# A change to a kernel

A Trainium2 kernel in raw Bass. Each change is traced through the code before it is run; then its result is given, and at the end why.

## The inputs

From the reference program:

~~~python
D_MODEL = 1024
BATCH = 1
SEQ = 512
DEPTH = 1
CHUNK = 64
N_META = 16
Q_BLOCK = 128
HEAD_DIM = 64
ROPE_DIM = HEAD_DIM // 4
ROPE_THETA = 500000.0
SB_HEADS = 8
DSA_HEADS = 8
KV_LATENT = 128
NOPE_DIM = HEAD_DIM - ROPE_DIM
IDX_HEADS = 8
IDX_DIM = 64
TOPK_MAX = 256
N_GROUPS = 4
EXP_PER_GROUP = 8
N_EXPERTS = N_GROUPS * EXP_PER_GROUP
TOP_E = 2
D_EXPERT = 512
EXPERT_BLOCK = 128
NORM_EPS = 1e-6
SB_W = SB_HEADS * HEAD_DIM
DSA_W = DSA_HEADS * HEAD_DIM
SPLITS = (SB_W, SB_W, SB_W, DSA_W, KV_LATENT, ROPE_DIM, IDX_HEADS * IDX_DIM, IDX_DIM, IDX_HEADS, D_MODEL, D_MODEL)
IN_WIDTH = 3 * SB_W + DSA_W + KV_LATENT + ROPE_DIM + IDX_HEADS * IDX_DIM + IDX_DIM + IDX_HEADS + 2 * D_MODEL
D_MIX = D_MODEL
CONV_CH = D_MIX // 2
CONV_GROUPS = 8
CONV_K = 3
N_HEADS = 8
N_KV_HEADS = 2
ATTN_WIDTH = N_HEADS * HEAD_DIM
KV_WIDTH = N_KV_HEADS * HEAD_DIM
IN_WIDTH_2 = 3 * CONV_CH + ATTN_WIDTH + 2 * KV_WIDTH
WINDOW = 128
BLOCK = 128
N_BUCKETS = 32
MAX_DISTANCE = 128
def setup_inputs(seed=0):
    out = dict(first_inputs(seed))
    for name, value in second_inputs(seed + 1).items():
        if name != "x":
            out[name + "_2"] = value
    return out
def setup_inputs(seed=0):
    import zlib
    import numpy as np
    out = dict(_drawn_inputs(seed))
    spreads = {}
    factors = {'b_group': 2.943,
     'b_router': 2.982,
     'q_norm_g_2': 4.786,
     'k_norm_g_2': 4.656,
     'sinks_2': 200.0}
    for name, (base, spread) in spreads.items():
        noise = np.random.default_rng([zlib.crc32(name.encode()), seed]).standard_normal(out[name].shape)
        drawn = base * np.exp(spread * noise) if base else spread * noise
        out[name] = jnp.asarray(drawn.astype(out[name].dtype))
    for name, factor in factors.items():
        out[name] = (out[name] * factor).astype(out[name].dtype)
    return out
~~~

## The kernel

This version passes the check below. Parts that the changes do not touch are left out, as marked.

~~~python
import numpy as np
import concourse.bass as bass
from concourse import mybir
from concourse.alu_op_type import AluOpType as ALU
from contextlib import ExitStack
from functools import partial
F32 = mybir.dt.float32
F32R = mybir.dt.float32r
U32 = mybir.dt.uint32
I32 = mybir.dt.int32
F16 = mybir.dt.float16
ACT = mybir.ActivationFunctionType
# ... lines 13 to 20 left out
        self.sem, self.by, self.n, self.at, self.total = sem, by, 0, {}, None
# ... lines 22 to 40 left out
    def then_inc(self, sem, value):
        return self
# ... lines 43 to 47 left out
    def wait_ge(self, sem, value):
        if value > self.seen.get(id(sem), 0):
            self.seen[id(sem)] = value
            if not self.counting:
                self.eng.wait_ge(sem, value)
# ... lines 53 to 88 left out
ARENA = 53200
RING = 4096
O_TEMP = 16384
# ... lines 92 to 103 left out
class Stage:
    def __init__(self, counter, name, engines):
        has = engines.split()
        self.pe = counter(name + "_pe") if "pe" in has else None
        self.ac = counter(name + "_act") if "ac" in has else None
        self.dv = counter(name + "_dve") if "dv" in has else None
        self.po = counter(name + "_pool") if "po" in has else None
# ... lines 111 to 120 left out
def build(nc, A, ctx):
    with nc.sbuf_tensor("arena", [128, ARENA], F32) as AR:
# ... lines 123 to 131 left out
    def alias(off, words):
        if (off, words) not in names:
            with ExitStack() as before:
                if off:
                    before.enter_context(nc.sbuf_tensor(f"before_{off}_{words}", [128, off], F32))
                with nc.sbuf_tensor(f"rounded_{off}_{words}", [128, words], F32R) as r:
# ... lines 138 to 141 left out
    def at(off, n):
        return AR[:, off:off + n]
    def at3(off, a, b):
        return AR[:, off:off + a * b].rearrange("p (a b) -> p a b", a=a)
    def short(off, n):
        return AR[:, off:off + n // 2].bitcast(F16)
# ... lines 148 to 171 left out
    o = O_TEMP
# ... lines 173 to 194 left out
    SQ = at3(O_TEMP + 8 * TK, 8, TK)
# ... lines 196 to 210 left out
    d_index_rows, d_query_rows = dma_counter("index_rows"), dma_counter("query_rows")
# ... lines 212 to 214 left out
        sp.dma_start(out=at(off, src.shape[1] if len(src.shape) == 2 else 4096), in_=src).then_inc(*ring[slot](*name))
    FULL, XONLY = halves(TK), [(0, T)]
    def inputs_sp(sp):
        sp.dma_start(out=MT, in_=A["metaT"]).then_inc(*d_gain())
        sp.dma_start(out=VEC, in_=A["vec"]).then_inc(*d_gain())
# ... lines 220 to 222 left out
        sp.dma_start(out=at(0, 1024), in_=A["wp1"][0][:, 0:1024]).then_inc(*d_block())
        sp.dma_start(out=CST[:, 0:C_ONE], in_=A["cst"][:, 0:C_ONE]).then_inc(*d_in())
        sp.dma_start(out=CST[:, C_NEG:C_N], in_=A["cst"][:, C_NEG:C_N]).then_inc(*d_in())
        sp.dma_start(out=at(1024, 3072), in_=A["wp1"][0][:, 1024:4096]).then_inc(*ring[0]("wp1", 0))
        fetch(sp, 1, RING, A["wp1"][1], "wp1", 1)
        sp.dma_start(out=COS, in_=A["cos"]).then_inc(*d_tab())
        sp.dma_start(out=SIN, in_=A["sin"]).then_inc(*d_tab())
        sp.dma_start(out=WUK, in_=A["wukT"]).then_inc(*d_tab())
        sp.dma_start(out=WUV, in_=A["wuv"]).then_inc(*d_tab())
# ... lines 232 to 258 left out
    def norm1_dv(dv):
# ... lines 260 to 265 left out
        for k in range(8):
            dv.wait_ge(*N1.ac["upper", k])
            dv.scalar_tensor_tensor(u_part(k, 1), XT[:, k, :], gain(k), u_part(k, 0).bitcast(F32), ALU.mult, ALU.subtract).then_inc(
                *N1.dv("lower", k))
# ... lines 270 to 307 left out
    def proj_sp(sp):
        sp.wait_ge(*P.dv["split", 3])
        fetch(sp, 0, 0, A["wp1"][2], "wp1", 2)
        sp.wait_ge(*P.dv["split", 7])
        fetch(sp, 1, RING, A["wp1"][3], "wp1", 3)
        sp.wait_ge(*P.dv["split", 11])
# ... lines 314 to 317 left out
        sp.wait_ge(*P.dv["split", 15])
# ... lines 319 to 322 left out
        sp.wait_ge(*P.dv["split", 17])
# ... lines 324 to 330 left out
        sp.dma_start(out=KID[64:128, :], in_=KIX[0:64, :]).then_inc(*d_rot())
# ... lines 332 to 340 left out
    def split_upper(ac, i):
        raw, there = proj_raw(i)
        ac.wait_ge(*there)
        if i >= 3:
            ac.wait_ge(*P.pe["chunk", i - 3])
        ac.activation(parts(WSP1[i % 3], 8)[:, 0], raw, ACT.Copy).then_inc(*P.ac("split", i))
    def split_lower(dv, i):
        raw, there = proj_raw(i)
        v = parts(WSP1[i % 3], 8)
        dv.wait_ge(*there)
        dv.wait_ge(*P.ac["split", i])
        dv.tensor_tensor(v[:, 1], raw, v[:, 0].bitcast(F32), ALU.subtract).then_inc(*P.dv("split", i))
    def proj_pe(pe):
# ... lines 354 to 358 left out
        def project(j, b, hs, base):
            pe.wait_ge(*P.dv["split", j])
            claim(*range(b, b + len(hs)))
            w = parts(WSP1[j % 3], 8)
            for i, (a, n) in enumerate(hs):
                for k in range(8):
                    pe.wait_ge(*N1.dv["lower", k])
# ... lines 366 to 496 left out
            dv.tensor_tensor(t2, PS[:, b, :], si, ALU.mult).then_inc(*P.dv(name, "read"))
# ... lines 498 to 594 left out
    U_LO = [alias(O_TEMP + 2 * TK * y, 2 * TK)[:, :].rearrange("p (k t) -> p k t", k=2)[:, :, META:TK] for y in range(4)]
# ... lines 596 to 611 left out
    def gate_lower(po, i):
        for half in range(2):
            po.wait_ge(*D.ac["upper", i, half])
            po.tensor_tensor(gate_lo(i, half), gate_raw(i, half), GATE_HI[i % 3][half].bitcast(F32), ALU.subtract).then_inc(
                *D.po("lower", i, half))
# ... lines 617 to 693 left out
        ac.activation(e, e, ACT.Exp, scale=-1.0).then_inc(*S.ac())
        ac.wait_ge(*S.ac.now())
        ac.activation(e, e, ACT.Ln, bias=1.0).then_inc(*S.ac(*name))
# ... lines 697 to 742 left out
    def stick_dv(dv):
        for h in range(8):
# ... lines 745 to 752 left out
            if h in (1, 2, 3, 4):
                y = h - 1
                dv.wait_ge(*S.ac["u", y])
                dv.tensor_tensor(U_LO[y], UT[:, 2 * y:2 * y + 2, META:TK],
                                 U_HI[y].bitcast(F32), ALU.subtract).then_inc(*S.dv("u", y))
# ... lines 758 to 766 left out
        po.affine_select(out=x, in_=x, pattern=[[1, 128]], compare_op=ALU.is_gt, fill=0.0,
                         base=0, channel_multiplier=-1).then_inc(*S.po(*name))
# ... lines 769 to 781 left out
    OLAT = at3(O_TEMP + 8 * TK, 8, T)
    YB = QI
    o_va = O_TEMP + 8 * TK + 4 * TK + 4 * T
# ... lines 785 to 805 left out
        sp.dma_start(out=XT[:, :, META:TK], in_=A["xT"].rearrange("(k p) t -> p k t", p=128)).then_inc(*d_x2())
        wait_all(sp, D)
    def sparse_pe(pe):
# ... lines 809 to 814 left out
        def gate():
# ... lines 816 to 818 left out
            for k in range(8):
                pe.wait_ge(*D.po["lower", i, k // 4])
# ... lines 821 to 826 left out
        def index(n):
            nk, np_, w = keys_of(n)
            for j in range(4):
                for i in range(np_):
                    for x in range(2):
                        p0, b = 64 * x, 2 * x + i
                        claim(b)
                        ins = pe.matmul(PS[:, b, 0:w], QI[p0:p0 + 64, j, 128 * n:128 * n + 128],
                                        (KID if x else KIX)[p0:p0 + 64, i * w:i * w + w], True, True)
                        if i == np_ - 1:
                            ins.then_inc(*D.pe("index", n, 2 * j + x))
                        bank[b] = D.ac["index", n, 2 * j + x]
# ... lines 839 to 869 left out
        index(0)
        gate()
        gate()
        for n in range(4):
            if n < 3:
                index(n + 1)
# ... lines 876 to 889 left out
    def sparse_ac(ac):
# ... lines 891 to 898 left out
        def index(n):
            nk, np_, w = keys_of(n)
            for h in range(8):
                b = 2 * (h % 2)
                if n or h > 1:
                    ac.wait_ge(*(D.dv["score", n, h - 2] if h > 1 else D.dv["score", n - 1, h + 6]))
                ac.wait_ge(*D.pe["index", n, h])
                ac.activation(RS[h % 2][:, 0:nk].rearrange("p (a b) -> p a b", a=np_), PS[:, b:b + np_, 0:w], ACT.Relu).then_inc(
                    *D.ac("index", n, h))
        gate_upper(ac, 1)
        index(0)
# ... lines 910 to 912 left out
        before = None
        for n in range(4):
            nk, _, _ = keys_of(n)
            if n < 3:
                index(n + 1)
# ... lines 918 to 945 left out
    def sparse_dv(dv):
# ... lines 947 to 949 left out
        def scores(n):
            sc = SCM[n % 2]
            for h in range(8):
                dv.wait_ge(*D.ac["index", n, h])
# ... lines 954 to 981 left out
        before = None
# ... lines 983 to 1016 left out
    def sparse_po(po):
        made = [1]
        def lower(count):
# ... lines 1020 to 1023 left out
        lower(16)
        wait_all(po, D)
    U = Stage(counter, "up", "pe ac dv")
    o = O_TEMP + 8 * TK
    ZT = [at3(o + 1024 * i, 2, T) for i in range(2)]; o += 2048
    YR = [[alias(x + 2048 * i, 2048) for i in range(2)] for x in (O_TEMP, o)]; o += 4096
# ... lines 1030 to 1032 left out
    assert o_qi + 4 * T + 4096 <= O_TEMP + 21904
# ... lines 1034 to 1045 left out
    def rows_lower(dv, x, i):
        v = parts(YR[x][i], 2)
        dv.wait_ge(*U.ac["y", x, i])
        dv.tensor_tensor(v[:, 1], Y2[x][:, 2 * i:2 * i + 2, :], v[:, 0].bitcast(F32), ALU.subtract).then_inc(*U.dv("y", x, i))
    def split_up(ac, i):
        raw, there, kk = up_raw(i)
        ac.wait_ge(*there)
# ... lines 1053 to 1055 left out
    def split_rest(dv, i):
        raw, there, kk = up_raw(i)
        v = parts(WSPU[i % 4], kk)
        dv.wait_ge(*there)
        dv.wait_ge(*U.ac["w", i])
        dv.tensor_tensor(v[:, 1], raw, v[:, 0].bitcast(F32), ALU.subtract).then_inc(*U.dv("w", i))
# ... lines 1062 to 1064 left out
        sp.dma_start(out=WGR[:, :, 0:36], in_=A["wgr"].rearrange("p (k e) -> p k e", k=8)).then_inc(*d_rt())
        sp.dma_start(out=BGR, in_=A["bgr"]).then_inc(*d_rt())
        sp.dma_start(out=SNK, in_=A["snk"]).then_inc(*d_rt())
        sp.dma_start(out=RB8[0:32, :], in_=A["relb"]).then_inc(*d_rt())
        sp.dma_start(out=HOT[0:32, :], in_=A["hot"]).then_inc(*d_rt())
        sp.dma_start(out=GFF, in_=A["gffn"]).then_inc(*d_rt())
# ... lines 1071 to 1144 left out
    def up_dv(dv):
# ... lines 1146 to 1152 left out
        for m in range(4):
# ... lines 1154 to 1167 left out
            dv.tensor_tensor(v[:, 1], ZT[m % 2], v[:, 0].bitcast(F32), ALU.subtract).then_inc(*U.dv("zr", m))
# ... lines 1169 to 1181 left out
    o = O_TEMP + 2 * RING
# ... lines 1183 to 1238 left out
    PLACES = [(5, O_TEMP + RING), (4, O_TEMP), (1, RING), (7, o_free), (0, 0), (2, 2 * RING), (3, 3 * RING), (6, o_w2x), (8, o_utok)]
# ... lines 1240 to 1245 left out
        sp.dma_start(out=at(off, 4096), in_=A[MATS[i % 3]][i // 3].rearrange(ROWS_IN[i % 3], p=128)).then_inc(
            *ring[s]("expert", i))
# ... lines 1248 to 1268 left out
    def route_pe(pe):
# ... lines 1270 to 1296 left out
        ins.then_inc(*R.pe("index"))
# ... lines 1298 to 1325 left out
    def route_dv(dv):
# ... lines 1327 to 1388 left out
        dv.tensor_tensor(XD, XP, XD, ALU.subtract).then_inc(*R.dv())
# ... lines 1390 to 1405 left out
        dv.tensor_tensor(RBASE, rows, RTM, ALU.subtract).then_inc(*R.dv())
# ... lines 1407 to 1414 left out
        dv.wait_ge(*R.pe["index"])
# ... lines 1416 to 1422 left out
        for i in range(2):
            dv.tensor_copy(XI[64 * i:64 * i + 64, :].bitcast(U32), FILL[64 * i:64 * i + 64, i:32:2]).then_inc(
                *(R.dv("index") if i else R.dv()))
# ... lines 1426 to 1428 left out
        dv.tensor_copy(YI.bitcast(U32), FILL[:, NS:2 * NS]).then_inc(*R.dv("y index"))
# ... lines 1430 to 1433 left out
        dv.tensor_tensor(GF, EV[:, :, 1], EV[:, :, 0], ALU.subtract).then_inc(*R.dv("gap"))
# ... lines 1435 to 1453 left out
        po.indirect_dma_start(out=XR[g % 2], out_offset=None, in_=xu,
                              in_offset=bass.IndirectOffsetOnAxis(ap=XI[:, g:g + 1].bitcast(U32), axis=0),
                              bounds_check=T - 1, oob_is_err=False).then_inc(*d_x[g % 2]("x", g))
    def store_y(po, s, x, inc):
        po.indirect_dma_start(out=yb, out_offset=bass.IndirectOffsetOnAxis(ap=YI[:, s:s + 1].bitcast(U32), axis=0),
                              in_=YS[x], in_offset=None, bounds_check=4 * T + 127, oob_is_err=False).then_inc(*inc)
    def route_po(po):
# ... lines 1461 to 1466 left out
        po.wait_ge(*R.dv["index"])
# ... lines 1468 to 1748 left out
        sp.dma_start(out=rs, in_=RSC).then_inc(*d_bias("rs"))
# ... lines 1750 to 1759 left out
    o = O_TEMP
# ... lines 1761 to 1770 left out
    assert o >= O_TEMP + 16384
    BI = at3(o, 8, 256); o += 2048
    RSC = AR[0:8, o:o + 384]; o += 384
# ... lines 1774 to 1842 left out
    def final_dv(dv, ahead):
        def own():
            dv.wait_ge(*FN.dv.now())
        def rest(k):
            v = parts(HNR[k // 2], 2)
            dv.wait_ge(*F.ac["hn", k])
            dv.scalar_tensor_tensor(v[:, 1, k % 2, :], HNF[:, k, :], MOD[:, k:k + 1], v[:, 0, k % 2, :].bitcast(F32),
                                    ALU.add, ALU.subtract).then_inc(*F.dv("hn", k))
# ... lines 1851 to 1891 left out
    def splits_ac(ac):
        made = [0]
        def ahead(j):
            while made[0] < min(j, 26):
                i = made[0]
                made[0] += 1
                raw, there = mix_raw(i)
                ac.wait_ge(*there)
# ... lines 1900 to 1903 left out
    def splits_dv(dv):
        made = [0]
        def ahead(j):
            while made[0] < min(j, 26):
                i = made[0]
                made[0] += 1
                raw, there = mix_raw(i)
                v = parts(WSPF[i % 4], 8)
                dv.wait_ge(*there)
                dv.wait_ge(*F.ac["w", i])
                dv.tensor_tensor(v[:, 1], raw, v[:, 0].bitcast(F32), ALU.subtract).then_inc(*F.dv("w", i))
# ... lines 1915 to 1920 left out
    def mix_pe(pe):
        final_pe(pe)
        before = [None] * 8
# ... lines 1924 to 1926 left out
        def product(j, b, ks, rows, there):
            w = parts(WSPF[j % 4], 8)
            for k in ks:
                pe.wait_ge(*there(k))
# ... lines 1931 to 2041 left out
        def there(k):
            return F.dv["conv split", k // 2] if k < 4 else F.dv["y split", 3]
        def begin(i):
# ... lines 2045 to 2047 left out
            product(18 + i, b, (0, 1), rows, there)
        before[4:6] = [F.dv["uc", 3], F.dv["yc", 3]]
        before[3] = F.dv["score", 3]
# ... lines 2051 to 2058 left out
        before[0], before[1], before[2], before[6] = F.dv["mean", 3], F.dv["normed", 3], F.dv["normed", 3], F.ac["y square", 3]
        for i in range(8):
# ... lines 2061 to 2066 left out
            for k in ks:
                pe.wait_ge(*there(k))
# ... lines 2069 to 2077 left out
    def mix_ac(ac):
# ... lines 2079 to 2123 left out
        def normed(r):
            ac.wait_ge(*F.dv["normed", r])
            for y in range(2):
                ac.activation(parts(YZ[y], 2)[:, 0, :, 128 * r:128 * r + 128], YT2[:, 2 * y:2 * y + 2, 128 * r:128 * r + 128],
                              ACT.Copy).then_inc(*F.ac("y split", r, y))
        def conv_split(i):
# ... lines 2130 to 2134 left out
            ac.activation(parts(HCR[i], 2)[:, 0], YC[:, 2 * i:2 * i + 2, :], ACT.Copy).then_inc(*F.ac("conv split", i))
# ... lines 2136 to 2172 left out
    def mix_dv(dv):
# ... lines 2174 to 2239 left out
        def split(r):
            for y in range(2):
                v = parts(YZ[y], 2)[:, :, :, 128 * r:128 * r + 128]
                dv.wait_ge(*F.ac["y split", r, y])
                dv.tensor_tensor(v[:, 1], YT2[:, 2 * y:2 * y + 2, 128 * r:128 * r + 128], v[:, 0].bitcast(F32),
                                 ALU.subtract).then_inc(*(F.dv("y split", r) if y else F.dv()))
        def conv_split(i):
            v = parts(HCR[i], 2)
            dv.wait_ge(*F.ac["conv split", i])
            dv.tensor_tensor(v[:, 1], YC[:, 2 * i:2 * i + 2, :], v[:, 0].bitcast(F32), ALU.subtract).then_inc(
                *F.dv("conv split", i))
        dv.wait_ge(*d_bias.end())
        for i in range(12):
# ... lines 2253 to 2278 left out
            if i in SCALES:
                split(SCALES[i])
# ... lines 2281 to 2288 left out
        split(2)
        means(3)
        normed(3)
        split(3)
# ... lines 2293 to 2304 left out
    KEYS = at3(O_TEMP + 1536, 16, 128)
    xs = nc.dram_tensor("xs", [128, 8, 512], F32, kind="Internal").ap()
    hs = nc.dram_tensor("hs", [128, 8, 512], F32, kind="Internal").ap()
    DT, SMALL_T = 320, 64
    gd = nc.dram_tensor("gd", [128, 32, DT, 4], F32, kind="Internal").ap()
    o = O_TEMP + 1536
# ... lines 2311 to 2315 left out
    assert o <= 2 * O_TEMP
    o = 2 * O_TEMP
# ... lines 2318 to 2363 left out
    PARTS16 = short(OW + 4640, 2 * DT).rearrange("p (s t) -> p s t", s=2)
# ... lines 2365 to 2368 left out
    FH = [alias(O_TEMP + 9216 + 1024 * k, 1024) for k in range(5)] + [alias(O_EQ + 1024 * k, 1024) for k in range(3)]
    WQH = [alias(O_TEMP, 1024), alias(O_EQ + 3072, 1024)]
    o = O_TEMP + 9216 + 5 * 1024
    FU = [o, 0, 2048, 2 * RING, 2 * RING + 2048, RING, RING + 2048, 0]
    assert o + 2048 <= 2 * O_TEMP
    FUH = [alias(x, 1024) for x in FU]
    FUL = [alias(x + 1024, 1024) for x in FU]
    FP = [at(3 * RING + DT * i, DT) for i in range(8)]
# ... lines 2377 to 2379 left out
    def query_rows(k):
        return FH[k][:, :].rearrange("p (s t) -> p s t", s=2)
# ... lines 2382 to 2399 left out
        sp.dma_start(out=KEYS, in_=A["keysT"]).then_inc(*d_keys())
# ... lines 2401 to 2403 left out
        sp.dma_start(out=xs, in_=X).then_inc(*d_xs("xs"))
        sp.dma_start(out=hs, in_=H2).then_inc(*d_xs("hs"))
# ... lines 2406 to 2413 left out
    def keys_pe(pe):
# ... lines 2415 to 2427 left out
        for c in range(16):
# ... lines 2429 to 2433 left out
            for k in range(8):
                pe.wait_ge(*Y.ac["rows", k])
                pe.matmul(PS[:, f, :], w[0][:, k, :], query_rows(k)[:, 0, :], k == 0, False)
            pe.wait_ge(*Y.po["wq", c])
            for k in range(8):
                pe.matmul(PS[:, f, :], w[1][:, k, :], query_rows(k)[:, 0, :], False, False)
            for k in range(8):
                pe.wait_ge(*K.dv["rows", k])
                ins = pe.matmul(PS[:, f, :], w[0][:, k, :], query_rows(k)[:, 1, :], False, k == 7)
# ... lines 2443 to 2446 left out
        for u in range(8):
            pe.wait_ge(*Y.po["lower", u])
# ... lines 2449 to 2453 left out
            for k in range(8):
                hv = query_rows(k)[:, :, 0:DT]
                for i, (x, y) in enumerate(THREE):
                    ins = pe.matmul(PS[:, u % 3, 0:DT], w[x][:, k, :], hv[:, y, :], k == 0 and i == 0, k == 7 and i == 2)
# ... lines 2458 to 2460 left out
    def out_first(ac, u):
        ac.wait_ge(*Y.pe["product", u])
        ac.activation(FP[u], PS[:, u % 3, 0:DT], ACT.Gelu_apprx_tanh).then_inc(*Y.ac("out", u))
    def keys_ac(ac):
# ... lines 2465 to 2480 left out
        for k in range(8):
            ac.wait_ge(*N3.dv["out", k])
            ac.activation(query_rows(k)[:, 0], H2[:, k, :], ACT.Identity, bias=MOD[:, 24 + k:25 + k]).then_inc(*Y.ac("rows", k))
# ... lines 2484 to 2526 left out
    def keys_dv(dv):
# ... lines 2528 to 2559 left out
        for k in range(8):
            dv.wait_ge(*Y.ac["rows", k])
            dv.scalar_tensor_tensor(query_rows(k)[:, 1], H2[:, k, :], MOD[:, 24 + k:25 + k], query_rows(k)[:, 0].bitcast(F32),
                                    ALU.add, ALU.subtract).then_inc(*K.dv("rows", k))
# ... lines 2564 to 2575 left out
        dv.tensor_copy(SF, SI.bitcast(U32)).then_inc(*K.dv("index"))
        wait_all(dv, K)
    def keys_po(po):
        def query_rest(c):
            po.wait_ge(*Y.ac["wq", c])
            po.tensor_tensor(query_lower(c)[:, :], query_raw(c), WQH[c % 2][:, :].bitcast(F32), ALU.subtract).then_inc(
                *Y.po("wq", c))
        def first_rest(u):
            po.wait_ge(*Y.ac["upper", u])
            po.tensor_tensor(FUL[u][:, :], at(FU[u] + 1024, 1024), FUH[u][:, :].bitcast(F32), ALU.subtract).then_inc(
                *Y.po("lower", u))
# ... lines 2587 to 2596 left out
            if c in FIRST_SPLIT:
                first_rest(FIRST_SPLIT[c])
        sums(6)
        first_rest(5)
        first_rest(6)
        first_rest(7)
        wait_all(po, K)
        po.wait_ge(*d_xs["hs"])
    G = Stage(counter, "gather", "pe ac dv po")
    d_gd = [[dma_counter(f"gd{i}{j}") for j in range(4)] for i in range(2)]
    d_small = dma_counter("small")
    SPL = [alias(x, 2048) for x in (8192, 6144, 4096, 2048, 0)]
    FB = 3 * RING
    GG_W = 2 * DT + SMALL_T
    assert FB + 8 * DT <= FB + 3072 == 15360
    rows = [O_TEMP + 2048 + 1024 * i for i in range(6)] + [15360] + [O_TEMP, O_TEMP + 1024] + [FB + 1024 * i for i in range(3)]
    o = O_TEMP + 128 * SMALL_T
    assert rows[5] + 1024 == o
    H2R = at3(o, 8, DT)
    GSL = [o + 4 * DT * i for i in range(2)]; o += 8 * DT
    RAW = [o, o + 2048, 10240]; o += 4096
    G_FIRST = [o, o + 768]
    slots = [o]; o += GG_W
    W32 = [at3(o + 64 * i, 2, 32) for i in range(4)]; o += 256
    assert max(o, G_FIRST[1] + 768) <= 2 * O_TEMP
    o = 2 * O_TEMP
    HSR = [alias(o + 4 * DT * i, 4 * DT) for i in range(4)]; o += 16 * DT
    slots += [o, o + GG_W]; o += 2 * GG_W
    ZS, WT, BOTH = at(o, 128), at(o + 128, 64), at(o + 192, 64); o += 256
    Z2 = at(o, SMALL_T); o += SMALL_T
    slots += [o]; o += GG_W
    assert o <= O_IT
    GGR = [alias(x, GG_W) for x in slots]
    o = OW
    GE = [at(o + DT * i, DT) for i in range(3)]; o += 3 * DT
    H2T = at(o, 1024); o += 1024
    H2T2 = at(o, 1024); o += 1024
    QUARTER_OF = [0, 0, 1, 1, 2, 2, 3, 3, 0, 0, 0, 0, 0, 0]
    ROWS_OF = [at(x, 1024) for x in [o, o + 1024] + rows]
    H2S = at3(FB + 8 * DT, 8, 512 - DT)
    assert FB + 8 * DT + 8 * (512 - DT) == O_TEMP
    assert o + 2048 <= 52624
    LEAD = 2
    QUADS_OF = (32, 32, 16)
# ... lines 2641 to 2647 stand in the diff
        n = max(n for n in CHOICE if CHOICE[n] <= q4)
        return n, q4 - CHOICE[n]
    def tile_of(q4):
        return min(q4 // 32, 2)
    def g_of(x):
        o = 0 if x % 2 else O_TEMP
        return AR[:, o:o + 8192].rearrange("p (a t r) -> p a t r", a=32, r=4)
    def hs_parts(y):
        return HSR[y][:, :].rearrange("p (s k t) -> p s k t", s=2, k=2)
    OCTS = QUADS // 2
# ... lines 2658 to 2664 stand in the diff
    def of_oct(o8):
        m = tile_of(2 * o8)
        t0 = 8 * o8 - 128 * m
        return m, turned16(m)[:, :, t0:t0 + 8].rearrange("p s (g t) -> p s g t", g=4)
    PARTS = ((0, 0), (0, 4), (1, 0), (1, 4))
    IPARTS = ((0, 0), (0, 8), (1, 0), (1, 8))
    def own_of(n, s, i):
        return SF[:, n].rearrange("p (h s) i -> p s i h", s=2)[:, s, i:i + 8].unsqueeze(3).to_broadcast([128, 8, 8, 16])
    def own_indices(s, h):
        v = SF3.rearrange("p (h s) k -> p h s k", s=2)
        return v[:, h:h + 4, s, :].unsqueeze(2).to_broadcast([128, 4, 16, 16])
    def gather_pe(pe):
        def codes(n, part):
            s, i0 = IPARTS[part]
            pe.wait_ge(*G.ac["identity"])
            if n and part == 0:
                pe.wait_ge(*G.dv["eq", n, 1, 8])
            pe.wait_ge(*(G.po if n else G.dv)["own", n, s, i0])
            for i in range(i0, i0 + 8):
                ins = pe.matmul(codes_of(n)[:, 128 * s:128 * s + 128], ID16, EQ[n > 0][s][:, i, :], i == 0, i == 15)
            if part == 3:
                ins.then_inc(*G.pe("codes", n))
        def turn(n):
            pe.wait_ge(*G.ac["codes", n])
            pe.wait_ge(*G.dv["split"])
            if n == 2:
                pe.wait_ge(*G.dv["number", n])
            if n:
                pe.wait_ge(*G.dv["it", n - 1])
            for s in range(4):
                ins = pe.transpose(turned16(n)[:, s, :], (IAB16 + [x[:, 128 * n:128 * n + 128] for x in WHL])[s], ID16)
            if n == 2:
                ins = pe.transpose(PS[:, 7, 384:512], NUMF, IDENT)
            ins.then_inc(*G.pe("turn", n))
        for part in range(4):
            codes(0, part)
        turn(0)
        pe.wait_ge(*Y.ac["out", 7])
        for m in range(3):
            for x4 in range(QUADS_OF[m]):
                q4 = FIRST[m] + x4
                o8, b = q4 // 2, q4 % 6
                i = o8 % NB
                pe.wait_ge(*G.dv["hot", o8])
                pe.wait_ge(*G.po["hot", o8])
                pe.wait_ge(*G.ac["hot", o8])
                if q4 > 5:
                    pe.wait_ge(*G.ac["g", q4 - 6])
                for x in range(4):
                    t = 4 * (q4 % 2) + x
                    for part in (UPW, LOW):
                        ins = pe.matmul(PS[:, b, 128 * x:128 * x + 128], EQS[i][:, 1, t // 2, :, t % 2], part[i][:, t // 2, :, t % 2], part is UPW, part is LOW)
                ins.then_inc(*G.pe("g", q4))
                n, step = chosen_in(q4)
                if step in SUM:
                    codes(n, SUM.index(step))
                if step == TURN:
                    turn(n)
    def gather_ac(ac):
        def own():
            for s, i in IPARTS:
                ac.activation(OWN[s][:, i:i + 8].rearrange("p i (h k) -> p i h k", h=8), own_of(0, s, i), ACT.Copy).then_inc(
                    *G.ac("own", 0, s, i))
        def codes(n):
            ac.wait_ge(*G.pe["codes", n])
            ac.activation(short(OW + 5024, 256), codes_of(n), ACT.Copy).then_inc(*G.ac("codes", n))
        def exps(n):
            if n == 0:
                ac.wait_ge(*G.dv["px"])
                ac.activation(PX, PX, ACT.Exp).then_inc(*G.ac("px"))
            elif n == 2:
                ac.wait_ge(*G.dv["pxs"])
                ac.activation(PXS, PXS, ACT.Exp).then_inc(*G.ac("pxs"))
        def weighted(o8):
            i = o8 % NB
            ac.wait_ge(*G.dv["first8", o8])
            low = low_by_scalar(o8)
            for x in range(2):
                ac.activation(UPW[i][:, 3, :, x], EQS[i][:, 0, 3, :, x], ACT.Copy, scale=WSC[:, 0, o8, x:x + 1]).then_inc(
                    *(G.ac("hot", o8) if x and not low else G.ac()))
            for x in range(low):
                ac.activation(LOW[i][:, 3, :, x], EQS[i][:, 0, 3, :, x], ACT.Copy, scale=WSC[:, 1, o8, x:x + 1]).then_inc(
# ... lines 2747 to 2752 stand in the diff
        for m in range(3):
            for x4 in range(QUADS_OF[m]):
                q4 = FIRST[m] + x4
                if q4 % 2 == 0 and q4 // 2 + LEAD < OCTS:
                    weighted(q4 // 2 + LEAD)
                x, y4 = q4 // 16, q4 % 16
                if x > 1 and y4 == 0:
                    for q in range(4):
                        ac.wait_ge(*d_gd[x % 2][q]["g", x - 2])
                ac.wait_ge(*G.pe["g", q4])
                ac.activation(g_of(x)[:, :, 4 * y4:4 * y4 + 4, :], PS[:, q4 % 6, :].rearrange("p (x a r) -> p a x r", x=4, r=4),
                              ACT.Copy, scale=1.0 / ONE16).then_inc(*G.ac("g", q4))
                if q4 == EARLY_SPLIT:
                    split_act(ac, 0)
                n, step = chosen_in(q4)
                if step == EXPS:
                    exps(n)
# ... lines 2770 to 2779 stand in the diff
        def own():
            dv.wait_ge(*G.dv.now())
        def pairs(n, *those):
            for s, i in those:
                eq, mine = EQ[n > 0][s][:, i:i + 8, :], OWN[s][:, i:i + 8, :]
                own()
                dv.wait_ge(*G.ac["identity"])
                if n:
                    dv.tensor_tensor(eq, PH[s][:, 128 * n:128 * n + 128].unsqueeze(1).to_broadcast([128, 8, 128]), io[:, i:i + 8].unsqueeze(2).to_broadcast([128, 8, 128]),
                                     ALU.is_equal).then_inc(*G.dv("eq", n, s, i))
                else:
                    dv.tensor_tensor(eq.rearrange("p i (b a) -> p i b a", a=8),
                                     PH[s][:, 0:128].rearrange("p (b a) -> p b a", a=8).unsqueeze(1).to_broadcast([128, 8, 16, 8]),
                                     IOR[:, i:i + 8].unsqueeze(2).to_broadcast([128, 8, 16, 8]), ALU.is_equal).then_inc(*G.dv())
                    dv.wait_ge(*G.ac["own", n, s, i])
                    own()
                    dv.tensor_tensor(eq, eq, mine, ALU.mult).then_inc(*G.dv("own", n, s, i))
        def places():
            best = TV[:, 0:3].rearrange("p n h k -> p (n h) k")
            ti = TI[:, 0:3].rearrange("p n h k -> p (n h k)").bitcast(U32)
            first, second = PH
            own()
            dv.tensor_tensor(PX, best, best[:, :, 0:1].to_broadcast([128, 24, 16]), ALU.subtract).then_inc(*G.dv("px"))
            dv.tensor_scalar(EIGHTHS, ti, 3, None, ALU.logical_shift_right).then_inc(*G.dv())
            dv.tensor_scalar(QUARTERS, ti, 2, None, ALU.logical_shift_right).then_inc(*G.dv())
            dv.tensor_copy(RANK, ti).then_inc(*G.dv())
            own()
            dv.tensor_copy(first, EIGHTHS).then_inc(*G.dv())
            dv.tensor_copy(second, QUARTERS).then_inc(*G.dv())
            own()
            dv.tensor_scalar(first, first, -1.0, 0.0, ALU.add, ALU.max).then_inc(*G.dv())
            own()
            dv.scalar_tensor_tensor(first, second, -6.0, first, ALU.add, ALU.max).then_inc(*G.dv())
            own()
            dv.scalar_tensor_tensor(first, RANK, -48.0, first, ALU.add, ALU.max).then_inc(*G.dv())
            own()
            dv.tensor_scalar(second, first, 8.0, 8.0, ALU.mult, ALU.add).then_inc(*G.dv())
            dv.tensor_scalar(CAP_AT, first, 4.0, 24.0, ALU.mult, ALU.add).then_inc(*G.dv())
            own()
            dv.scalar_tensor_tensor(second, first, 16.0, second, ALU.mult, ALU.min).then_inc(*G.dv())
            dv.scalar_tensor_tensor(CAP_AT, first, 48.0, CAP_AT, ALU.add, ALU.min).then_inc(*G.dv())
            own()
            dv.tensor_tensor(second, second, CAP_AT, ALU.min).then_inc(*G.dv())
            own()
            dv.tensor_tensor(second, RANK, second, ALU.subtract).then_inc(*G.dv())
        def weights():
# ... lines 2826 to 2836 left out
            dv.scalar_tensor_tensor(WHL[1], flat, ONE16, WHL[0], ALU.mult, ALU.subtract).then_inc(*G.dv("split"))
# ... lines 2838 to 2847 left out
        def last_tile():
            own()
            dv.tensor_tensor(PXS.rearrange("p (h k) -> p h k", h=8), TV[:, 3], TV[:, 3, :, 0:1].to_broadcast([128, 8, 16]),
                             ALU.subtract).then_inc(*G.dv("pxs"))
            dv.tensor_copy(SF3, SF[:, 3]).then_inc(*G.dv())
        def number():
            dv.wait_ge(*G.ac["codes", 2])
            dv.scalar_tensor_tensor(NUMF, IAB16[0], 128.0, IAB16[1], ALU.mult, ALU.add).then_inc(*G.dv("number", 2))
            own()
            dv.tensor_copy(NUM2.bitcast(U32), NUMF).then_inc(*G.dv("idx", 2))
        def equal(o8):
            i, (m, there) = o8 % NB, of_oct(o8)
            dv.wait_ge(*G.dv["it", m])
            if o8 >= NB:
                dv.wait_ge(*G.pe["g", 2 * (o8 - NB) + 1])
            for s in range(2):
                dv.tensor_tensor(EQS[i][:, s], IO2.rearrange("p (a t) -> p a t", t=2).unsqueeze(1).to_broadcast([128, 4, 128, 2]),
                                 there[:, s].unsqueeze(2).to_broadcast([128, 4, 128, 2]), ALU.is_equal).then_inc(
                    *(G.dv("eq8", o8) if s else G.dv("first8", o8)))
        def weighted(o8):
            i, (m, there) = o8 % NB, of_oct(o8)
            dv.wait_ge(*G.dv["first8", o8])
            dv.tensor_tensor(UPW[i][:, 0:3], EQS[i][:, 0, 0:3], there[:, 2, 0:3].unsqueeze(2).to_broadcast([128, 3, 128, 2]),
                             ALU.mult).then_inc(*G.dv("hot", o8))
        dv.wait_ge(*K.ac["s", 14])
        dv.tensor_copy(io, IO[:, 0:16]).then_inc(*G.dv())
        dv.wait_ge(*G.ac["identity"])
        places()
        pairs(0, *IPARTS)
        weights()
        turned_in(0)
        equal(0)
        equal(1)
        weighted(0)
        for m in range(3):
            for x4 in range(QUADS_OF[m]):
                q4 = FIRST[m] + x4
                o8 = q4 // 2 + LEAD
                if q4 % 2 == 0 and o8 < OCTS:
                    equal(o8)
                if q4 % 2 == 0 and o8 <= OCTS:
                    weighted(o8 - 1)
                n, step = chosen_in(q4)
                if (n, step) == (2, 0):
                    last_tile()
                if step in PICK:
                    pairs(n, IPARTS[PICK.index(step)])
                if (n, step) == (2, NUMBER):
# ... lines 2896 to 2910 stand in the diff
            eq = EQ[1][s][:, i:i + 8].rearrange("p i (h k) -> p i h k", h=8)
            po.tensor_tensor(eq, eq, own_of(n, s, i), ALU.mult).then_inc(*G.po("own", n, s, i))
        def weighted(o8):
            i, w = o8 % NB, 4 - low_by_scalar(o8) // 2
            po.wait_ge(*G.dv["first8", o8])
            po.tensor_tensor(LOW[i][:, 0:w], EQS[i][:, 0, 0:w],
                             PARTS16[:, 1, 8 * o8:8 * o8 + 2 * w].rearrange("p (g t) -> p g t", t=2).unsqueeze(2).to_broadcast([128, w, 128, 2]),
                             ALU.mult).then_inc(*G.po("hot", o8))
        for o8 in range(LEAD):
            weighted(o8)
        for m in range(3):
            for x4 in range(QUADS_OF[m]):
                q4 = FIRST[m] + x4
                if q4 % 2 == 0 and q4 // 2 + LEAD < OCTS:
                    weighted(q4 // 2 + LEAD)
# ... lines 2926 to 2931 stand in the diff
    AHEAD = 3
    UNITS = dense_units()
    LOOP, TAIL = UNITS[:-3], (125, 126, 127)
    assert tuple(UNITS[-3:]) == tuple(("v", x) for x in TAIL)
    FEW, REST, ROUNDS = SMALL_T, 128, 32
    DOTS, FEW_DOTS, SUMS = {}, {}, {}
    for k in range(FEW):
        FEW_DOTS.setdefault(3 + 52 * k // FEW, []).append(k)
    for k in range(REST):
        DOTS.setdefault(57 + 88 * k // REST, []).append(k)
        SUMS.setdefault(148 + 92 * k // REST, []).append(k)
    WEIGHTS = {56: "few", 146: "rest"}
    ROUND = {63 + 175 * r // 31: r for r in range(ROUNDS)}
    FOLD = {240: "few", 244: "rest"}
    ROWS_IN_TURN = []
    for j in range(len(UNITS)):
        ROWS_IN_TURN += [("few dot", k, 0) for k in FEW_DOTS.get(j, [])]
        ROWS_IN_TURN += [("dot", k, 0) for k in DOTS.get(j, [])]
        ROWS_IN_TURN += [("sum", k, 0) for k in SUMS.get(j, [])]
        if j in ROUND:
            ROWS_IN_TURN += [("round", ROUND[j], c) for c in range(2)]
    ROW_NO = {x: i for i, x in enumerate(ROWS_IN_TURN)}
    def unit(kind, x):
        return UNITS.index((kind, x))
    def rows_of(*x):
        i = ROW_NO[x]
        return ROWS_OF[i % len(ROWS_OF)], d_rows[i % len(ROWS_OF)]["row", i]
    def raw_piece(sp, c):
        sp.dma_start(out=at(RAW[c % 3], 2048), in_=A["uv"][c]).then_inc(*ring[c % 3]("raw", c))
    def g_piece(sp, p):
        sp.dma_start(out=at(GSL[p % 2], 4 * DT), in_=gd[:, p].rearrange("p t r -> p (t r)")).then_inc(*ring[3 + p % 2]("g", p))
    def g_slice(x):
        return at(GSL[(x // 4) % 2], 4 * DT).rearrange("p (t r) -> p t r", r=4)[:, :, x % 4]
    TURNED_ROWS = [at(O_TEMP + 2048 + 1024 * i, 1024) for i in range(3)]
    def dense_sp(sp):
        def write(x, q):
# ... lines 2968 to 2973 stand in the diff
        sp.dma_start(out=H2S, in_=hs[:, :, DT:512]).then_inc(*d_hrest("rest"))
        for x in range(3):
            sp.wait_ge(*G.ac["g", 16 * x + 15])
            for q in range(4):
                write(x, q)
        sp.wait_ge(*G.dv["px2"])
        sp.wait_ge(*G.dv["idx", 2])
        for c in range(2):
            sp.dma_start(out=PXS2[64 * c:64 * c + 64, :], in_=PX2[64:128, 64 * c:64 * c + 64]).then_inc(*d_small())
            sp.dma_start(out=IDX2[64 * c:64 * c + 64, :], in_=NUM2[64:128, 64 * c:64 * c + 64]).then_inc(*d_small())
        sp.wait_ge(*d_gd[1][0]["g", 1])
        sp.wait_ge(*d_gd[0][0]["g", 2])
        for p in range(2):
            sp.dma_start(out=at3(G_FIRST[p], 192, 4), in_=gd[:, p, 0:192, :]).then_inc(*ring[3 + p]("g", p))
        sp.wait_ge(*G.ac["g", 63])
        for q in (3, 2, 1, 0):
            write(3, q)
        wait_all(sp, G)
        write(4, 0)
        def piece(c):
            sp.wait_ge(*E.dv["split", 2 * (c - 3) + 1])
            if c >= 8 and c % 4 == 0 and c < 124 - 3:
                p = c // 4 + 1
                kind, x = UNITS[2 * c - 4]
                assert (kind, x) == ("u", 4 * p)
                if p > 3:
                    sp.wait_ge(*E.dv["weighted", 4 * p - 5])
                sp.wait_ge(*d_gd[0][p // 8]["g", 4])
                g_piece(sp, p)
            raw_piece(sp, c)
        sp.wait_ge(*d_gd[1][0]["g", 3])
        sp.wait_ge(*d_gd[0][0]["g", 4])
        g_piece(sp, 2)
        piece(3)
        write(4, 1)
        piece(4)
        write(4, 2)
        piece(5)
        write(4, 3)
        for c in range(6, len(UNITS) // 2):
            if c == 40:
                sp.wait_ge(*E.dv["idx", 3])
                sp.dma_start(out=X, in_=xs).then_inc(*d_xl("x"))
            piece(c)
# ... lines 3018 to 3020 left out
        sp.dma_start(out=out[:, :, DT:T], in_=X[:, :, DT:T]).then_inc(*d_out())
        for n in (0, 2, 1):
            t0, t1 = 128 * n, min(128 * n + 128, DT)
# ... lines 3024 to 3027 left out
    def gated(x):
        return at(FB + DT * x, DT) if x < 8 else GE[x % 3]
    def gg_of(x):
        return GGR[x % 4][:, 0:2 * DT].rearrange("p (s t) -> p s t", s=2)
# ... lines 3032 to 3060 left out
    def dense_pe(pe):
# ... lines 3062 to 3079 left out
                if name == "few":
                    for p in (0, 64):
                        ins = pe.matmul(PS[p:p + 64, 6 + k // 4, c:c + 128], H2S[:, k, 0:FEW], IDENT, True, True)
                else:
                    ins = pe.transpose(PS[:, 6 + k // 4, c:c + 128], H2S[:, k, FEW:FEW + 128], IDENT)
            ins.then_inc(*E.pe("few rows" if name == "few" else "rows"))
        def few_weights():
            pe.wait_ge(*E.dv["w", "few"])
            for c in range(2):
                p = 64 * c
                ins = pe.matmul(PS[p:p + 64, 6, 0:64], Z2[p:p + 64, :], IDENT[p:p + 64, p:p + 64], True, True)
            ins.then_inc(*E.pe("wt"))
        def fold_few():
            pe.wait_ge(*E.ac["few sum"])
            for k in range(4):
                ins = pe.transpose(PS[:, 6, 128 * k:128 * k + 128], H2T2[:, 128 * k:128 * k + 128], IDENT)
            ins.then_inc(*E.pe("fold", "few"))
        def fold_rest():
            pe.wait_ge(*E.dv["sum", REST - 1])
            pe.wait_ge(*E.dv["fold", "few", 7])
            pe.wait_ge(*E.ac["gelu", 127])
            for k in range(8):
                ins = pe.transpose(PS[:, 6 + k // 4, 128 * (k % 4):128 * (k % 4) + 128], H2T[:, 128 * k:128 * k + 128], IDENT)
            ins.then_inc(*E.pe("fold", "rest"))
        def sums_of(j, x, n):
            gg, v = gg_of(x), SPL[j % 5][:, :].rearrange("p (s d) -> p s d", s=2)
            if n < 2:
                for i, (y, z) in enumerate(THREE):
                    for half in range(2):
                        ins = pe.matmul(PS[:, 2 * n + half, :], gg[:, z, 128 * n:128 * n + 128], v[:, y, 512 * half:512 * half + 512],
                                        x == 0 and i == 0, x == 127 and i == 2)
                return ins
            for half in range(2):
                ins = pe.matmul(PS[:, 4 + half, :], GGR[x % 4][:, 576:704], v[:, 0, 512 * half:512 * half + 512], x == 0, False)
            for half in range(2):
                ins = pe.matmul(PS[0:64, 4 + half, :], gg[:, 0, 256:DT], v[:, 1, 512 * half:512 * half + 512], False, x == 127)
            return ins
        def turn(n):
            pe.wait_ge(*E.ac["turned", n])
            pe.wait_ge(*E.dv["turned", n])
            for k in range(8):
                rows = TURNED_ROWS[n][:, 128 * k:128 * k + 128]
                if n < 2:
                    ins = pe.transpose(PS[:, 2 * n + k // 4, 128 * (k % 4):128 * (k % 4) + 128], rows, IDENT)
# ... lines 3124 to 3131 stand in the diff
            if j == 1:
                pe.wait_ge(*G.ac["g", QUADS - 2])
            if j == 2:
                rows_of_hidden("few")
            elif j == 4:
                rows_of_hidden("rest")
            if x > 8 and kind == "u":
                pe.wait_ge(*(E.ac["gelu", x - 1] if x > 9 else E.ac["rows"]))
            if kind == "u":
                w = SPL[j % 5][:, :].rearrange("p (s k b) -> p s k b", s=2, k=8)
                for k in range(8):
                    hv = hs_parts(k // 2)[:, :, k % 2, :]
                    for i, (y, z) in enumerate(THREE):
                        ins = pe.matmul(PS[:, 7, 0:DT], w[:, y, k, :], hv[:, z, :], k == 0 and i == 0, k == 7 and i == 2)
            else:
                pe.wait_ge(*E.dv["gg", x])
                sums_of(j, x, 1)
                ins = sums_of(j, x, 2)
                ins = sums_of(j, x, 0)
            ins.then_inc(*E.pe("done", j))
            if WEIGHTS.get(j - 2) == "few":
                few_weights()
            if j in ROUND:
                gather_round(ROUND[j])
            if j in FOLD:
                (fold_rest if FOLD[j] == "rest" else fold_few)()
        for n in (0, 2, 1):
            for x in TAIL:
                pe.wait_ge(*E.dv["split", unit("v", x)])
                pe.wait_ge(*E.dv["gg", x])
                ins = sums_of(unit("v", x), x, n)
            ins.then_inc(*E.pe("tile", n))
            if n == 2:
                turn(0)
        turn(2)
        turn(1)
    def split_act(ac, j):
        if j >= 5:
            ac.wait_ge(*E.pe["done", j - 5])
        elif j:
            ac.wait_ge(*d_gd[1][4 - j]["g", 3])
        if j == 4:
            ac.wait_ge(*E.dv["weighted", 7])
        ac.wait_ge(*ring[(j // 2) % 3]["raw", j // 2])
        ac.activation(SPL[j % 5][:, 0:1024], at(RAW[(j // 2) % 3] + 1024 * (j % 2), 1024), ACT.Copy).then_inc(*E.ac("split", j))
    def dense_ac(ac):
        def split(j):
            split_act(ac, j)
        def upper(x, e):
# ... lines 3181 to 3184 left out
            ac.activation(GGR[x % 4][:, 2 * DT:GG_W], e[:, 256:DT], ACT.Copy).then_inc(*E.ac("gg", x))
        split(1)
        split(2)
        for x in range(4):
            upper(x, gated(x))
        for j, (kind, x) in enumerate(UNITS):
            if j + AHEAD < len(UNITS):
                split(j + AHEAD)
# ... lines 3193 to 3198 left out
            if kind == "u":
# ... lines 3200 to 3203 left out
                ac.activation(e, PS[:, 7, 0:DT], ACT.Gelu_apprx_tanh).then_inc(*E.ac("gelu", x))
# ... lines 3205 to 3218 left out
    def dense_dv(dv):
        def split(j):
            s = SPL[j % 5]
            dv.wait_ge(*E.ac["split", j])
            if j == 4:
                dv.wait_ge(*E.dv["weighted", 7])
            dv.tensor_tensor(s[:, 1024:2048], at(RAW[(j // 2) % 3] + 1024 * (j % 2), 1024), s[:, 0:1024].bitcast(F32),
                             ALU.subtract).then_inc(*E.dv("split", j))
# ... lines 3227 to 3231 left out
        def product(x):
            e, p = at(FB + DT * x, DT), x // 4
# ... lines 3234 to 3238 left out
        def product_end(x):
            e, p = at(FB + DT * x, DT), x // 4
            dv.tensor_tensor(e[:, 256:DT], e[:, 256:DT], g_of(4)[:, p, :, x % 4], ALU.mult).then_inc(*E.dv("weighted", x))
        def lower(x, e):
            gg = gg_of(x)
            dv.wait_ge(*E.ac["gg", x])
            dv.tensor_tensor(gg[:, 1, :], e, gg[:, 0, :].bitcast(F32), ALU.subtract).then_inc(*E.dv("gg", x))
        def choice():
# ... lines 3247 to 3278 left out
            dv.tensor_tensor(PI[1], PI[2], PI[1], ALU.subtract).then_inc(*E.dv())
# ... lines 3280 to 3308 left out
        split(1)
        lower(0, gated(0))
        product_end(2)
        product_end(3)
        lower(1, gated(1))
        split(2)
        for x in range(4, 8):
            if x < 6:
                lower(x - 2, gated(x - 2))
# ... lines 3318 to 3320 left out
        for j, (kind, x) in enumerate(UNITS):
            if j + AHEAD < len(UNITS):
                split(j + AHEAD)
# ... lines 3324 to 3327 left out
            elif kind == "v" and x < 124:
                if x == 4:
                    weigh(8)
                lower(x + 4, gated(x + 4))
            for k in FEW_DOTS.get(j, []):
                row, there = rows_of("few dot", k, 0)
                dv.wait_ge(*E.ac["few rows"])
                dv.wait_ge(*there)
                dv.tensor_tensor_reduce(row, row, H2T2, 1.0, 0.0, ALU.mult, ALU.add, Z2[:, k:k + 1]).then_inc(*E.dv("few dot", k))
            for k in DOTS.get(j, []):
                row, there = rows_of("dot", k, 0)
                dv.wait_ge(*E.ac["rows"])
                dv.wait_ge(*there)
                dv.tensor_tensor_reduce(row, row, H2T, 1.0, 0.0, ALU.mult, ALU.add, ZS[:, k:k + 1]).then_inc(*E.dv("dot", k))
            for k in SUMS.get(j, []):
                row, there = rows_of("sum", k, 0)
                dv.wait_ge(*there)
# ... lines 3345 to 3369 left out
            if j in FOLD:
# ... lines 3371 to 3373 left out
                for k in range(8):
                    c = 128 * (k % 4)
                    src = PS[:, 6, c + 64 * (k // 4):c + 64 * (k // 4) + 64] if few else PS[:, 6 + k // 4, c:c + 128]
                    dst = X[:, k, DT:DT + FEW] if few else X[:, k, DT + FEW:T]
# ... lines 3378 to 3382 left out
        def folded(n):
            dv.wait_ge(*E.pe["turned", n])
            for k in range(8):
                if n == 2:
                    src, dst = PS[:, 4, 64 * k:64 * k + 64], X[:, k, 256:DT]
# ... lines 3388 to 3525 left out
~~~

## The check

Each version is built for the chip and then run in the instruction-level simulator with its race detector on. The run must end, and the outputs must be finite and agree with the reference within bounds. A version can fail by a data race, a semaphore race, a deadlock, NaN or inf, wrong values, a read of memory that it has not written, or a refusal by the build. The simulator fills memory that was never written with NaN and refuses most reads of bytes that still belong to an earlier tile.

## Change 1, to the kernel above

~~~diff
--- before.py
+++ after.py
@@ -2641,7 +2641,7 @@
     FIRST = (0, 32, 64, 80)
     QUADS = 80
     CHOICE = {1: 0, 2: 32}
-    EARLY_SPLIT, H_AT = 14, (22, 26, 50, 55)
+    EARLY_SPLIT, H_AT = 14, {50: 2, 55: 3}
     EXPS, PICK, SUM, CODES, TURN = 0, (9, 10, 11, 12), (13, 14, 15, 16), 17, 20
     NUMBER, THERE = 19, 22
     def chosen_in(q4):
@@ -2658,7 +2658,7 @@
     def codes_of(n):
         return PS[:, 6, 128:384] if n == 1 else PS[:, 7, 0:256]
     def low_by_scalar(o8):
-        return 2 if o8 % 2 else 0
+        return 2 if o8 % 4 else 0
     def turned16(n):
         there = PS[:, 6, 256:512] if n == 1 else PS[:, 7, 0:256]
         return there.bitcast(F16).rearrange("p (s t) -> p s t", s=4)
@@ -2747,6 +2747,10 @@
                     *(G.ac("hot", o8) if x else G.ac()))
         own()
         exps(0)
+        for y in range(2):
+            for s in range(2):
+                there = AR[:, O_TEMP + 9216 + 2048 * y:O_TEMP + 9216 + 2048 * y + 2048].rearrange("p (k s t) -> p k s t", k=2, s=2)
+                ac.activation(hs_parts(y)[:, s], there[:, :, s, 0:DT], ACT.Copy).then_inc(*(G.ac("h", y) if s else G.ac()))
         codes(0)
         for o8 in range(LEAD):
             weighted(o8)
@@ -2770,10 +2774,9 @@
                 if step == CODES:
                     codes(n)
                 if q4 in H_AT:
-                    y = H_AT.index(q4)
+                    y = H_AT[q4]
                     ac.wait_ge(*d_hl["h"])
-                    if y > 1:
-                        ac.wait_ge(*G.pe["codes", 2])
+                    ac.wait_ge(*G.pe["codes", 2])
                     ac.activation(hs_parts(y)[:, 0], H2R[:, 2 * y:2 * y + 2, :], ACT.Copy).then_inc(*G.ac("h", y))
     def gather_dv(dv):
         io = PS[:, 6, 0:16]
@@ -2896,15 +2899,6 @@
                     number()
                 if step == THERE:
                     turned_in(n)
-                if q4 - 4 in H_AT:
-                    y = H_AT.index(q4 - 4)
-                    hv = hs_parts(y)
-                    dv.wait_ge(*G.ac["h", y])
-                    dv.tensor_tensor(hv[:, 1], H2R[:, 2 * y:2 * y + 2, :], hv[:, 0].bitcast(F32), ALU.subtract).then_inc(*G.dv("h", y))
-                if q4 == EARLY_SPLIT + 4:
-                    dv.wait_ge(*E.ac["split", 0])
-                    dv.tensor_tensor(SPL[0][:, 1024:2048], at(RAW[0], 1024), SPL[0][:, 0:1024].bitcast(F32), ALU.subtract).then_inc(
-                        *G.dv("lower"))
     def gather_po(po):
         def pick(n, s, i):
             po.wait_ge(*G.dv["eq", n, s, i])
@@ -2926,6 +2920,15 @@
                 n, step = chosen_in(q4)
                 if step in PICK:
                     pick(n, *IPARTS[PICK.index(step)])
+                if q4 - 1 in H_AT:
+                    y = H_AT[q4 - 1]
+                    hv = hs_parts(y)
+                    po.wait_ge(*G.ac["h", y])
+                    po.tensor_tensor(hv[:, 1], H2R[:, 2 * y:2 * y + 2, :], hv[:, 0].bitcast(F32), ALU.subtract).then_inc(*G.po("h", y))
+                if q4 == EARLY_SPLIT + 2:
+                    po.wait_ge(*E.ac["split", 0])
+                    po.tensor_tensor(SPL[0][:, 1024:2048], at(RAW[0], 1024), SPL[0][:, 0:1024].bitcast(F32), ALU.subtract).then_inc(
+                        *G.po("split"))
     E = Stage(counter, "dense", "pe ac dv")
     d_out = dma_counter("out")
     d_rows = [dma_counter(f"rows{i}") for i in range(len(ROWS_OF))]
@@ -2968,6 +2971,7 @@
             a0 = 2 if x > 2 and q == 0 else 8 * q
             sp.dma_start(out=gd[:, a0:8 * q + 8, 64 * x:64 * x + 64, :], in_=g_of(x)[:, a0:8 * q + 8]).then_inc(*d_gd[x % 2][q]("g", x))
         sp.wait_ge(*Y.pe["product", 7])
+        sp.wait_ge(*G.ac["h", 1])
         sp.dma_start(out=H2R, in_=hs[:, :, 0:DT]).then_inc(*d_hl("h"))
         for c in range(3):
             raw_piece(sp, c)
@@ -3124,8 +3128,8 @@
                 else:
                     ins = pe.matmul(PS[:, 4, 64 * k:64 * k + 64], rows, BOTH, True, True)
             ins.then_inc(*E.pe("turned", n))
-        pe.wait_ge(*G.dv["h", 3])
-        pe.wait_ge(*G.dv["lower"])
+        pe.wait_ge(*G.po["h", 3])
+        pe.wait_ge(*G.po["split"])
         for j, (kind, x) in enumerate(LOOP):
             if j:
                 pe.wait_ge(*E.dv["split", j])
~~~

### Trace

1. The hunks, in order.
 - `H_AT` becomes the dict `{50: 2, 55: 3}`; `EARLY_SPLIT` stays 14.
 - `low_by_scalar` returns 2 for `o8 % 4` nonzero, so also for o8 = 2, 6, 10...; touches `LOW[i]` and `WSC[:, 1]`.
 - `gather_ac`: four copies from `O_TEMP + 9216` into `HSR[0]`, `HSR[1]`, incrementing `G.ac("h", 0/1)`.
 - The loop part in `gather_ac` keeps y = 2, 3 and waits `G.pe["codes", 2]` always.
 - `gather_dv` loses the lower halves of h and the early split.
 - `gather_po` gains lower halves for y = 2, 3 and the early split, with `G.po("h", y)` and `G.po("split")`.
 - `dense_sp` waits `G.ac["h", 1]` before loading `H2R`.
 - `dense_pe` waits `G.po["h", 3]` and `G.po["split"]`.

2. `low_by_scalar`: is any part of `LOW` written twice or not at all? For o8 = 2, low = 2: GPSIMD takes `w = 4 - 2 // 2` = 3, groups 0:3; ScalarE writes group 3, x = 0 and 1. For o8 = 4, low = 0 and GPSIMD writes 0:4. The "hot" name is incremented once: on the UPW x = 1 copy when low is 0, otherwise on the LOW x = 1 copy. The matmul waits the DVE, GPSIMD and ScalarE "hot". Slot reuse is behind `first8`, which follows `G.pe["g", ...]` of the slot's previous owner. `WSC[:, 1, o8]` for o8 % 4 == 2 is a new read; its writer is in left-out lines, while `WSC[:, 0, o8]` is already read for every o8. No printed line contradicts it.

3. Source of the new copies: which data lies there? `FH` is `alias(O_TEMP + 9216 + 1024 * k, 1024)` for k = 0..4, viewed `(s t)` with s = 2, t = 512. The view for y = 0 covers k = 0, 1; y = 1 covers k = 2, 3; `(k s t)` matches. Input `[128, 2, 320]` equals output `hs_parts(y)[:, s]`, `[128, 2, 320]`. Both operands are SBUF, legal for ScalarE.

4. Are the values the same h as before? `query_rows(k)[:, 0]` is `H2 + MOD[:, 24+k]` rounded and `[:, 1]` the remainder. The old code split `H2R`, loaded from `hs`, filled from `H2`. Whether `H2` had the shift when dumped is not printed. The first eight units multiply `query_rows(k)[:, :, 0:DT]` and apply Gelu with no bias; later units multiply `hs_parts` and also apply Gelu with no bias. Both are the same layer, so the two sources have to be the same h. Copying already rounded halves changes nothing. Closed.

5. Are the FH bytes still intact and already written? The upper half was written by ScalarE, the lower by DVE with `K.dv("rows", k)`. The PE waited both before `product`, and `out_first` waits `Y.pe["product", u]`, so ScalarE is ordered after them before its gather work.
 Later writers: `H2R` spans O_TEMP + 8192..10752, over FH[0] and half of FH[1]. GSL shares its offset, since `o` moves only after GSL. `RAW[0]` is O_TEMP + 10752..12800 and `RAW[1]` 12800..14848. These are loaded by SP after the new `sp.wait_ge(*G.ac["h", 1])`, and the increment for y = 1 is on the last of the four copies. ScalarE is a strict FIFO queue by the Trainium skill's PSUM page, and the increment is attached to the copy itself, so it reports completion. `g_of` ends at O_TEMP + 8192.
 Could `EQ[0]` or `OWN` lie in FH? The old H2R and RAW loads waited for product 7 and nothing of the "codes" of tile 0, so such a placement would already have raced. Closed.

6. Destination: `HSR[0]` is 32768..34048 and `HSR[1]` 34048..35328. The old write was at q4 = 22 and 26; the new one is before `codes(0)`. Do any early readers live there? ScalarE has passed `own()` and `exps(0)`, hence `G.dv["px"]`, which DVE issues after `wait_all(dv, K)` of the key stage. Still running then are the DVE's `places`, `pairs(0)` and the PE's codes of tile 0, using `EQ[0]`, `OWN`, `RANK`, `CAP_AT` and others. Their offsets, `O_EQ` included, are in left-out lines. `HSR[0..1]` could not hold anything needed after q4 = 26, such as `EQ[1]`, `SF` or `PH`, which tile 2 reads. Buffers used only by tile 0 are not excluded by printed lines. `H2` is another candidate: its dump to `hs` is waited by GPSIMD, and the new copies name no wait on it. This stays open; no printed line shows an overlap.

7. Could the SP wait close a cycle? `G.ac["h", 1]` needs `G.dv["px"]`, which needs key-stage results and `G.ac["identity"]`. Nothing in `H2R`, the RAW pieces or `H2S` feeds that. SP then goes on to `write(0, q)` after `G.ac["g", 15]`; ScalarE at q4 = 14 needs RAW[0], loaded before that write. No cycle.

8. GPSIMD early split: at q4 = 16 it waits `E.ac["split", 0]`, issued by ScalarE after `G.pe["g", 14]`. That matmul needs o8 = 7, and GPSIMD has issued `weighted` up to 10 by q4 = 16, because the weighted line precedes the new lines. `SPL[0]` is 8192..10240 and clear of `g_of(odd)`, 0..8192. GPSIMD touches only SBUF here, and the form matches `first_rest`. Closed.

9. GPSIMD lower halves: at q4 = 51 it waits `G.ac["h", 2]`, made by ScalarE at q4 = 50 after `g 50`, o8 = 25. GPSIMD has done `weighted(27)` at q4 = 50. ScalarE also waits `codes 2`: the sums are at q4 = 45..48, with picks at 41..44, all earlier in GPSIMD's stream. At q4 = 56, y = 3 is the same shape. `H2R` reaches GPSIMD through ScalarE's `d_hl["h"]` wait. `HSR[2..3]` are written after `codes 2` on both engines. No hang.

10. The removed DVE block: which waits went with it? `G.dv["h", 3]` and `G.dv["lower"]` are replaced in `dense_pe`. `G.po["h", 3]` follows `G.ac["h", 3]`, which follows h 0 and h 1 on ScalarE, so all HSR halves are ordered. Reuse of RAW[0] by `piece(3)` was guarded by DVE order; now it is guarded by `wait_all(sp, G)`, and stage G has "po". GSL reuse of H2R by `g_piece(sp, 2)` is behind the same wait. `SPL[0]` reuse by unit 5 waits `E.pe["done", 0]`, after the PE's `G.po["split"]`. Closed.

11. Weighing. Source, values, reloads, engines and waits close on printed lines. The riskiest new access is the early write of `HSR[0..1]`; its release from the key stage rests on the `px` wait, while overlap with tile-0 temporaries or `H2` cannot be ruled out. The riskiest read, of FH, is closed by `sp.wait_ge(*G.ac["h", 1])`. The forecast is a pass, with a data race on `HSR[0..1]` as the main alternative.

Verdict before the run: it passes the check (chance of passing: 70 in 100).

### Result

The version read memory that it had not written, or went out of bounds.

~~~text
RuntimeError: Attempt to read data for sbuf tensor arena (id: 6) accessed memory that's potentially conflicting with
  - rounded_25600_1024 (line 137, 
~~~

## Trying a fix

The message, cut after `line 137`, says that a read through `arena` met bytes belonging to `rounded_25600_1024`. That name comes from `alias(off, words)`; 25600 is 16384 + 9216, or `O_TEMP + 9216`, so it is `FH[0]`, 1024 words. ScalarE and DVE wrote both halves of each row there through `query_rows(k)`, hence through the alias tensor. The new `there` in `gather_ac` names the same bytes through `AR`, a different tensor, before anything reloads them. Steps 3 and 5 matched address, shape and order, but not the owning tensor. `FH[1]` to `FH[3]` carry the same slip. A repair can read through the owning alias. One `there` spans two aliases, so each copy must take one k with both halves, still four copies. Moving `FH` into plain F32 views of `AR` would lose its F32R writes.

~~~diff
--- before.py
+++ after.py
@@ -2749,7 +2749,7 @@
         exps(0)
         for y in range(2):
-            for s in range(2):
-                there = AR[:, O_TEMP + 9216 + 2048 * y:O_TEMP + 9216 + 2048 * y + 2048].rearrange("p (k s t) -> p k s t", k=2, s=2)
-                ac.activation(hs_parts(y)[:, s], there[:, :, s, 0:DT], ACT.Copy).then_inc(*(G.ac("h", y) if s else G.ac()))
+            for k in range(2):
+                ac.activation(hs_parts(y)[:, :, k, :], query_rows(2 * y + k)[:, :, 0:DT].bitcast(F32), ACT.Copy).then_inc(
+                    *(G.ac("h", y) if k else G.ac()))
         codes(0)
         for o8 in range(LEAD):
~~~

Each source now lies in the alias that wrote it, and the bitcast form is already used by the DVE split. Input and output are both `[128, 2, 320]`, every part of `HSR[0]` and `HSR[1]` is written once, and `G.ac("h", y)` still sits on the second copy of each y, so the `H2R` load stays ordered. The first fault may have hidden a race over `HSR[0..1]`, whose earlier users stand in left-out lines; that is the main doubt. Chance of passing: 73 in 100.

The patched version passed the check.

The run confirms that the alias read passes the check, and the race on `HSR[0..1]` that the forecast feared was not reported. The patched version was not run on a chip. The patch only quiets the check: the same words reach the same places in four copies, with the same waits and the same order towards the `H2R` load. No overlap and no part of the change is given up.

## Why change 1 failed

The deciding rule comes from the check: most reads, this one among them, are refused while their bytes still belong to another tensor. They had been written, and no write through `AR` had taken them over. Before the change the printed code read the rounded rows there only through `query_rows(k)`, the writer's name, and took h for `HSR[0..1]` from `H2R`, which a load had filled through `AR`.

The failing read addresses the same bytes after PE waits that cover both writers, so by the printed code a chip would copy the same data: only the checker objects.

The trace in hindsight. Step 3 asked "which data lies there?", matched the offsets to `FH` and stopped at the address. Step 5 asked whether the bytes were written and not yet overwritten, again by address and order only. Neither asked under which name they were written. The code showed it: `alias` makes a separate tensor `rounded_{off}_{words}`, and printed reads of rounded halves go through the alias, as in `query_rows(k)[:, 0].bitcast(F32)` and `hv[:, 0].bitcast(F32)`.

Steps 5 and 11 therefore wrongly called the FH read closed: `sp.wait_ge(*G.ac["h", 1])` protects it from later loads, not from this refusal. It also named a race on `HSR[0..1]` as the main alternative. The patched version makes the same early writes there and passed, so the check found no such race. The recounted offsets and trip numbers in steps 5, 8 and 9 hold.

To carry over. When a change reads overlaid memory through a new view, check that the view's tensor is the one through which those bytes were last written, as well as the address and the order.
